# A change to a kernel

A Trainium2 kernel in raw Bass. Each change is traced through the code before it is run; then its result is given, and at the end why.

## The inputs

From the reference program:

~~~python
D_MODEL = 1024
BATCH = 1
SEQ = 128
DEPTH = 1
DEC_BATCH = 1
DEC_SEQ = 512
PAST_LEN = 128
GRID_W = 64
N_FOUR_GROUPS = 4
FOUR_GROUP = 128
FOUR_W = N_FOUR_GROUPS * FOUR_GROUP
N_HEADS = 4
HEAD_K = 128
HEAD_V = 128
HGRN_K_W = N_HEADS * HEAD_K
HGRN_V_W = N_HEADS * HEAD_V
D_FF = 2816
CHUNK = 32
N_MOD = 9
EPS = 1e-6
IN_COLS = FOUR_W + 3 * HGRN_K_W + 2 * HGRN_V_W + 2 * D_MODEL
kernel_name = "hybrid_fnet_hgrn2_macaron_diffusion_step"
_drawn_inputs = setup_inputs
def setup_inputs(seed: int = 0) -> dict:
    key = jax.random.key(seed)
    ks = jax.random.split(key, 17)
    n = jax.random.normal
    f32 = jnp.float32
    return {
        "x_prompt": n(ks[0], (BATCH, SEQ, D_MODEL), f32),
        "x_sample": n(ks[1], (DEC_BATCH, DEC_SEQ, D_MODEL), f32),
        "state_hgrn": 0.5 * n(ks[2], (DEC_BATCH, DEPTH, 2, N_HEADS, HEAD_K, HEAD_V), f32),
        "c": n(ks[3], (DEC_BATCH, D_MODEL), f32),
        "c_ctx": n(ks[4], (D_MODEL,), f32),
        "w_mod": 0.5 * D_MODEL ** -0.5 * n(ks[5], (DEPTH, D_MODEL, N_MOD * D_MODEL), f32),
        "b_mod": 0.01 * n(ks[6], (DEPTH, N_MOD * D_MODEL), f32),
        "norm_pre": 1.0 + 0.05 * n(ks[7], (DEPTH, 3, D_MODEL), f32),
        "norm_post": 1.0 + 0.05 * n(ks[8], (DEPTH, 3, D_MODEL), f32),
        "ffn_w_in": D_MODEL ** -0.5 * n(ks[9], (DEPTH, 2, D_MODEL, 2 * D_FF), f32),
        "ffn_w_out": D_FF ** -0.5 * n(ks[10], (DEPTH, 2, D_FF, D_MODEL), f32),
        "w_in": D_MODEL ** -0.5 * n(ks[11], (DEPTH, D_MODEL, IN_COLS), f32),
        "w_four": FOUR_W ** -0.5 * n(ks[12], (DEPTH, FOUR_W, D_MODEL), f32),
        "hgrn_gain": 1.0 + 0.05 * n(ks[13], (DEPTH, HGRN_V_W), f32),
        "w_hgrn": HGRN_V_W ** -0.5 * n(ks[14], (DEPTH, HGRN_V_W, D_MODEL), f32),
        "w_out": D_MODEL ** -0.5 * n(ks[15], (DEPTH, D_MODEL, D_MODEL), f32),
        "lb_logits": 0.5 * n(ks[16], (DEPTH + 1, 2, HGRN_K_W), f32),
    }
def setup_inputs(seed=0):
    import zlib
    import numpy as np
    out = dict(_drawn_inputs(seed))
    spreads = {}
    factors = {'state_hgrn': 8.0, 'norm_post': 3.451, 'hgrn_gain': 6.248}
    for name, (base, spread) in spreads.items():
        noise = np.random.default_rng([zlib.crc32(name.encode()), seed]).standard_normal(out[name].shape)
        drawn = base * np.exp(spread * noise) if base else spread * noise
        out[name] = __import__('jax').numpy.asarray(drawn.astype(out[name].dtype))
    for name, factor in factors.items():
        out[name] = (out[name] * factor).astype(out[name].dtype)
    return out
~~~

## The kernel

This version passes the check below. Parts that the changes do not touch are left out, as marked.

~~~python
import concourse.bass as bass
from concourse import mybir
P = 128
D = 1024
KT = D // P
CTX, LAT = 128, 512
T = CTX + LAT
HALF = T // 2
QT = T // 4
NCH = T // P
DFF = 2816
FT = DFF // P
# ... lines 13 to 22 left out
ALU = mybir.AluOpType
GROUP = ((0, 1, 2), (3, 4))
G_COLS = ((0, 384), (384, 640))
EARLY_PAIRS = 4
KEEP = [6, 7, 8, 9, 10]
STAGES = [
    ("in0", 2 * FT, [0, 1, 2, 11] + [0, 1, 2] * 14, False),
    ("out0A", FT, [1, 2, 0, 3], False), ("out0B", FT, [0, 4, 5, 1, 2], False),
    ("vuA", 8, [6, 1, 7, 2, 8, 0, 9, 10], False), ("vuB", 8, [6, 1, 7, 2, 8, 0, 9, 10], True),
    ("heads", 4 * NH, [1, 2, 0], False),
    ("merge", 3 * KT, [2, 0, 1], False),
    ("woA", KT, KEEP[:3] + [2, 0, 1] + KEEP[3:], False),
    ("woB", KT, KEEP[:3] + [2, 0, 1] + KEEP[3:], True),
    ("in1A", 2 * EARLY_PAIRS, KEEP[:2] + [2, 0, 1] + KEEP[2:], False),
    ("in1B", 2 * EARLY_PAIRS, KEEP[:2] + [2, 0, 1] + KEEP[2:], True),
    ("in1", 2 * (FT - EARLY_PAIRS), [2, 0, 1], False),
# ... lines 39 to 45 stand in the diff
MERGE += [("br", n) for n in range(EARLY_GATES)]
MERGE += [(kind, n) for n in range(EARLY_GATES, KT) for kind in ("ga", "gb", "br")]
# ... lines 48 to 53 stand in the diff
NLAT = 8 * HB
NF = NLAT + CTX
def plan():
    base, buf, free, order, need, fresh = {}, [], [], [], [], []
    held, landed = {}, {}
    for name, count, ring, again in STAGES:
        base[name] = len(buf)
        for n in range(count):
            i = len(buf)
            s = ring[n % len(ring)]
            buf.append(s)
            if again:
                free.append(None)
                order.append(order[i - count])
                need.append(None)
            else:
# ... lines 70 to 77 left out
    half = FT // 2
# ... lines 79 to 85 left out
    for n, after in ((0, branch), (1, branch), (2, branch), (6, base["woA"] - 1), (7, base["woA"] - 1)):
        free[base["woA"] + n] = after
    for n, after in ((0, base["woA"]), (1, base["woA"] + 1)) + tuple((n, base["in1A"] - 1) for n in (5, 6, 7)):
        free[base["in1A"] + n] = after
    return base, buf, free, order, need, fresh
def hybrid_step_kernel(nc, x_prompt, x_sample, state_hgrn, c, c_ctx, w_mod, b_mod, norm_pre, norm_post,
                       ffn_w_in, ffn_w_out, w_in, w_four, hgrn_gain, w_hgrn, w_out, lb_logits,
                       t_const, t_dft, t_mask, y_prompt, y_sample, new_state):
    BASE, BUF, FREE, ORDER, NEED, FRESH = plan()
# ... lines 95 to 97 left out
    top = [(nc.sbuf_base + 31) // 32 * 32]
    def place(name, shape, dtype, at=None):
        size = mybir.dt.size(dtype)
        for n in shape[1:]:
            size *= n
        if at is None:
            at = top[0]
            top[0] = (at + size + 31) // 32 * 32
        return nc.alloc_sbuf_tensor_at(name, shape, dtype, offset=at)
    XTOK = place("XTOK", [P, NCH, D], fp32)
    h_at = top[0]
    Hhi = place("Hhi", [P, KT, T], fp32r)
    Hlo = place("Hlo", [P, KT, T], fp32r)
    YB = place("YB", [P, KT, T], fp32, at=h_at)
    HL32 = place("HL32", [P, KT, T], fp32, at=h_at + KT * TB)
    mid_at = top[0]
    Mhi = place("Mhi", [P, FT, T], fp32r)
    Mlo = place("Mlo", [P, FT, T], fp32r)
    slab_at = [top[0] + 8192 * s for s in range(3)]
    top[0] += 3 * 8192
    TT = [place(f"TT{s}", [P, T], fp32) for s in (0, 1)]
    tt2_at = top[0]
# ... lines 120 to 125 stand in the diff
    VB = place("VB", [P, 36], fp32)
    MV = place("MV", [P, NMOD * KT, 2], fp32)
    Avec = place("Avec", [P, 3, KT, 2], fp32)
    Gvec = place("Gvec", [P, 3, KT, 2], fp32)
    LB = place("LB", [P, 5, 8], fp32)
# ... lines 131 to 136 stand in the diff
    def slab_buffer(name, at, row=P):
        step = KT * P * 4 if row == P else P * 4
        hi = place(f"{name}_hi", [P, KT, row], fp32r, at=at)
        lo = place(f"{name}_lo", [P, KT, row], fp32r, at=at + step)
        full = place(f"{name}_in", [P, KT, row], fp32, at=at + step)
        return hi[:, :, 0:P], lo[:, :, 0:P], full[:, :, 0:P]
    FIXED = [slab_buffer(f"W{s}", slab_at[s]) for s in range(3)]
    FIXED.append(slab_buffer("W3", h_at + KT * TB, T))
    FIXED += [slab_buffer(f"W{s}", tile_at(n), T) for s, n in ((4, FT + 4), (5, FT + 12))]
    KEPT = {
        "vuA": [slab_buffer(f"V{n}", tile_at(8) + 8192 * n) for n in range(5)],
        "woA": [slab_buffer(f"O{n}", at) for n, at in enumerate(
            (tile_at(20), tile_at(31), tile_at(31) + 8192, tile_at(24), tile_at(24) + 8192))],
        "in1A": [slab_buffer(f"I{n}", at) for n, at in enumerate(
            (tile_at(16), tile_at(38), tile_at(4), tile_at(4) + 8192, tile_at(4) + 2 * 8192))],
    }
    EXTRA = slab_buffer("W11", tile_at(14) - 8192)
    KEPT.update({"vuB": KEPT["vuA"], "woB": KEPT["woA"], "in1B": KEPT["in1A"]})
    W = []
    for name, count, _, _ in STAGES:
        W += [FIXED[s] if s < 6 else EXTRA if s == 11 else KEPT[name][s - 6] for s in BUF[len(W):len(W) + count]]
    JUNK = place("JUNK", [P, WIDE], fp32, at=tt2_at)
    GROW = place("GROW", [48, P], fp32, at=tt2_at)
    DFTS = place("DFTS", [P, 512], fp32, at=tt2_at)
    XH = place("XH", [P, KT, T], fp32, at=tile_at(0))
    rowsA = place("rowsA", [120, P], fp32, at=tile_at(8))
    rowsB = place("rowsB", [36, P], fp32, at=tile_at(8) + 512)
    modrow = [place(f"modrow{r}", [P, 512], fp32, at=tile_at(8) + 1024 + 2048 * r) for r in range(2)]
    late_at = [tile_at(MOD_LATE_FREE), tile_at(FT + MOD_LATE_FREE)]
    early_at = late_at[0] + 16384 + 2048
    modw = [place(f"modw{s}", [P, KT, 512], fp32, at=at)
            for s, at in enumerate((h_at + KT * TB, early_at, early_at + 16384, early_at + 2 * 16384))]
# ... lines 169 to 174 stand in the diff
    KD = place("KD", [P, 2, 2, T], fp32, at=tile_at(12))
    FD = place("FD", [P, 2, 2, T], fp32, at=tile_at(16))
    GT = place("GT", [P, NH, T], fp32, at=tile_at(20))
    AT = place("AT", [P, T], fp32, at=tile_at(24))
    UM = place("UM", [P, 2, WIDE], fp32, at=tile_at(24))
    KX = [place(f"KX{n}", [P, T], fp32, at=tile_at(25 + n)) for n in range(2)]
    OSQ = place("OSQ", [P, T], fp32, at=tile_at(27))
    ATN = place("ATN", [P, NCH, 32], fp32, at=tile_at(27))
    KTOK = place("KTOK", [P, 8, P], fp32, at=tile_at(28))
    SV = place("SV", [P, 2, 4, P], fp32, at=tile_at(28) + 4096)
    SO = place("SO", [P, 2, P], fp32, at=tile_at(28) + 8192)
    vri_at = tile_at(28) + 9216
    VRI = place("VRI", [P, 2, NF], fp32, at=vri_at)
    YF = place("YF", [P, NH, T], fp32, at=vri_at + 2 * TB)
    dft_at = vri_at + 6 * TB
    DFTL = place("DFTL", [P, 8, 512], fp32, at=dft_at)
    SGA = [place(f"SGA{n}", [P, T], fp32, at=tile_at(4 + n)) for n in range(EARLY_GATES)]
    SGB = [place(f"SGB{n}", [P, T], fp32, at=at) for n, at in enumerate((tile_at(7), vri_at, vri_at + TB))]
    Yhi = [place(f"Yhi{g}", [P, T], fp32r, at=dft_at + g * TB) for g in range(NH)]
    Ylo = [place(f"Ylo{g}", [P, T], fp32r, at=at)
           for g, at in enumerate((dft_at + 4 * TB, dft_at + 5 * TB, tile_at(16), tile_at(18)))]
    Ohi = [place(f"Ohi{g}", [P, T], fp32r, at=tile_at(24 + g)) for g in range(NH)]
    Olo = [place(f"Olo{g}", [P, T], fp32r, at=tile_at(n)) for g, n in enumerate((28, 29, 30, 17))]
    MGhi = place("MGhi", [P, KT, T], fp32r, at=tile_at(0))
    MGlo = place("MGlo", [P, KT, T], fp32r, at=tile_at(8))
    g_rows = nc.dram_tensor("g_rows", [48, P], fp32, kind="Internal").ap()
    PP = [nc.alloc_psum_tensor(f"PP{n}", [P, 2, 512], fp32) for n in range(4)]
    def bank(n):
        return PP[n // 2][:, n % 2, :]
    def quads(ap):
        return ap.rearrange("p (a b) -> p a b", b=P)
    def halves(n):
        return PP[n][:, :, 0:HALF]
    def flat(n):
        return PP[n][:, :, :].rearrange("p a b -> p (a b)")
    def near(n):
        return PP[n][:, 0, 0:NCH * 32].rearrange("p (a b) -> p a b", b=32)
    def far(n):
        return PP[n][:, 0, 0:NCH * 64].rearrange("p (a b) -> p a b", b=64)
# ... lines 214 to 218 left out
    def sem(name):
        if name not in sems:
            sems[name] = nc.alloc_semaphore(name)
        return sems[name]
# ... lines 223 to 229 left out
    def out_slabs(b):
        return KT // 2 if b == 1 else FT // 2
# ... lines 232 to 239 left out
    def y_need(b, t, blk):
        grp = int(t > 2)
        if t in (2, 4):
            return slab_done, BASE[out_stage(b, grp)] + (blk + 1) * out_slabs(b)
        return sem("y_done"), b * 6 + ((2 * blk + t) if t < 3 else 4 + blk) + 1
    def t_banks(b):
        return (2, 3) if b == 1 else (6, 7)
    def cond(t):
        return int(t > 0)
    def gains_of(t):
        return HL32[:, :, 3 * P:4 * P] if t == 0 else HL32[:, :, 4 * P:5 * P]
    def level_ap(tensor, hd, first, tokens, h):
        base = tensor[:, 0, hd % 2, first:first + tokens]
        return bass.AP(base.tensor, base.offset,
                       [[4 * T, P], [2 * h, tokens // (2 * h)], [2 * T + h, 2], [1, h]])
    def early_bank(grp, j, u):
# ... lines 256 to 261 stand in the diff
    block = block_cm.__enter__()
    @block.sync
    def _(sp):
        sp.dma_start(ident[:, :], t_const).then_inc(sem("const_in"), 16)
        sp.dma_start(rowsA[0:72, :], b_mod.rearrange("l (r q) -> (l r) q", q=P)).then_inc(sem("rows_in"), 16)
        sp.dma_start(rowsA[72:96, :], norm_pre.rearrange("l s (r q) -> (l s r) q", q=P)).then_inc(sem("rows_in"), 16)
        sp.dma_start(rowsA[96:120, :], norm_post.rearrange("l s (r q) -> (l s r) q", q=P)).then_inc(sem("rows_in"), 16)
        sp.dma_start(rowsB[0:4, :], hgrn_gain.rearrange("l (r q) -> (l r) q", q=P)).then_inc(sem("rows_in"), 16)
        sp.dma_start(rowsB[4:20, :], lb_logits.rearrange("l d (r q) -> (l d r) q", q=P)).then_inc(sem("rows_in"), 16)
        sp.dma_start(rowsB[20:28, :], c.rearrange("l (r q) -> (l r) q", q=P)).then_inc(sem("rows_in"), 16)
        sp.dma_start(rowsB[28:36, :], c_ctx.rearrange("(r q) -> r q", q=P)).then_inc(sem("rows_in"), 16)
        sp.dma_start(XTOK[:, 0, :], x_prompt[0]).then_inc(sem("x_in0"), 16)
        for t in range(1, NCH):
            sp.dma_start(XTOK[:, t, :], x_sample[0, (t - 1) * P:t * P, :]).then_inc(sem(f"x_in{t}"), 16)
        wm = w_mod[0].rearrange("(k p) n -> p k n", p=P)
        def load_early_mod(i):
            n = MOD_ROUNDS[i // 2][i % 2]
            sp.dma_start(modw[i][:, :, :], wm[:, :, n * 512:(n + 1) * 512]).then_inc(sem(f"modw_in{i}"), 16)
        def load(i, k0, kn, src):
            if FREE[i] >= 0:
                sp.wait_ge(slab_done, FREE[i] + 1)
            sp.dma_start(W[i][2][:, k0:k0 + kn, :], src).then_inc(raw_full[BUF[i]], 16)
        def load_wide(i, w, k, first_col):
            if FREE[i] >= 0:
                sp.wait_ge(slab_done, FREE[i] + 1)
            s = BUF[i]
            for kk in range(2):
                sp.dma_start(W[i][2][:, 4 * kk:4 * kk + 4, :],
                             w[:, k + kk, first_col:first_col + WIDE].rearrange("p (b c) -> p b c", c=P))\
                    .then_inc(raw_full[s], 16)
        def load_mod(i):
            s = i % 2
            sp.dma_start(modl[s][:, :, :], wm[:, :, (MOD_EARLY + i) * 512:(MOD_EARLY + i + 1) * 512])\
                .then_inc(sem(f"modl_in{s}"), 16)
# ... lines 296 to 298 left out
        def load_gains(b):
            sp.wait_ge(sem("g_out"), 16)
            sp.wait_ge(slab_done, BASE[OUT_A[b]])
            for cnd in range(2):
                src = bass.AP(g_rows.tensor, g_rows.offset + (16 * b + cnd) * P, [[0, P], [2 * P, KT], [1, P]])
                sp.dma_start(gains_of(cnd), src).then_inc(sem("g_in"), 16)
            if b == 0:
                sp.dma_start(YB[:, 0:7, tile_cols(4)], t_mask).then_inc(sem("mask_in"), 16)
# ... lines 307 to 311 left out
                    load_gains(b)
                load_wide(i + m, w, 2 * (m % n), m // n * WIDE)
        w0 = ffn_w_in[0, 0].rearrange("(k p) n -> p k n", p=P)
        def load_in0(n):
            first_col = n // 2 * P + n % 2 * DFF
            load(n, 0, KT, w0[:, :, first_col:first_col + P])
        load_early_mod(0)
        load_early_mod(1)
        for n in range(3):
            load_in0(n)
        load_early_mod(2)
        load_early_mod(3)
        load_in0(3)
        load_mod(0)
        sp.wait_ge(sem("mod_mm"), MOD_EARLY)
        load_mod(1)
# ... lines 328 to 335 stand in the diff
        load_out(0, 0, wo0)
        load_out(0, 1, wo0)
        wi = w_in[0].rearrange("(k p) n -> p k n", p=P)
        for m in range(8):
            load_wide(BASE["vuA"] + m, wi, 2 * (m % 4), (W_IN_V, 0)[m // 4])
        sp.wait_ge(sem("y_ss"), y_seq(0, 4, 1) + 1)
        sp.dma_start(DFTS[:, :], t_dft[:, 0:512]).then_inc(sem("dft_in"), 16)
        sp.dma_start(DFTL[:, :, :], t_dft[:, 512:512 + 8 * 512].rearrange("p (a b) -> p a b", b=512))\
            .then_inc(sem("dft_in"), 16)
        for hd in range(NH):
            for m, first_col in enumerate((W_IN_Q, W_IN_ZF, W_IN_ZB, W_IN_G)):
                at = first_col + hd * P
                load(BASE["heads"] + 4 * hd + m, 0, KT, wi[:, :, at:at + P])
        w4 = w_four[0].rearrange("(k p) n -> p k n", p=P)
        wh = w_hgrn[0].rearrange("(k p) n -> p k n", p=P)
        for m, (kind, n) in enumerate(MERGE):
# ... lines 352 to 364 left out
        for j in range(EARLY_PAIRS, FT):
# ... lines 366 to 369 left out
        for t in range(NCH - 1):
            sp.wait_ge(sem("x_new"), 2 * NCH + t + 1)
            dst = y_prompt[0] if t == 0 else y_sample[0, (t - 1) * P:t * P, :]
            sp.dma_start(dst, XTOK[:, t, :]).then_inc(sem("y_out"), 16)
        for half in range(2):
            cols = slice(half * WIDE, half * WIDE + WIDE)
            sp.wait_ge(sem("x_last"), half + 1)
            sp.dma_start(y_sample[0, 3 * P:4 * P, cols], XTOK[:, 4, cols]).then_inc(sem("y_out"), 16)
        sp.wait_ge(sem("y_out"), 16 * (NCH + 1))
    @block.gpsimd
    def _(pool):
# ... lines 381 to 389 left out
        for n, i in enumerate(FRESH):
# ... lines 391 to 398 left out
    def _(pe):
        mm = nc.tensor.matmul
        def passes(i, hi, lo):
            return enumerate(((W[i][0], hi), (W[i][0], lo), (W[i][1], hi)))
# ... lines 403 to 408 left out
        def slab(i, outs, x, spans, k_of=range(KT), lead=True, tail=True):
            for n, k in enumerate(k_of):
                hi, lo = x[n]
                for a, (w, src) in passes(i, hi, lo):
                    for out, (c0, c1) in zip(outs, spans):
                        m = mm(out[:, 0:c1 - c0], w[:, k, :], src[:, c0:c1],
# ... lines 415 to 417 left out
        def both(n):
            return PP[n][:, 0, :], PP[n][:, 1, :]
        h_tiles = [(Hhi[:, k, :], Hlo[:, k, :]) for k in range(KT)]
        def wide(i, hi, lo, k, tiles, bank_of, lead, tail, done=None, used_up=True):
            slab_ready(i)
            for t in tiles:
                out = quads(bank(bank_of(t)))
                for kk in range(2):
                    wh, wl = (w[:, 4 * kk:4 * kk + 4, :] for w in W[i][0:2])
                    xh, xl = hi[:, k + kk, tile_cols(t)], lo[:, k + kk, tile_cols(t)]
                    mm(out, xh, wh, start=lead and kk == 0, stop=False)
                    mm(out, xh, wl, start=False, stop=False)
                    m = mm(out, xl, wh, start=False, stop=tail and kk == 1)
# ... lines 431 to 433 left out
                m.then_inc(slab_done, 1)
        def stat(src, pr, one):
            for q in range(4):
                m = mm(PP[pr][32 * q:32 * q + 32, 0, 0:QT], one[:, 0:32], src[:, q * QT:(q + 1) * QT],
                       start=True, stop=True)
            return m
        def spread(pr):
            for q in range(4):
                at = q % 2 * QT
                m = mm(PP[pr][:, q // 2, at:at + QT], SEL[:, q, :], RQ[:, :], start=True, stop=True)
            return m
        def transpose(out, in_):
            k = in_.shape[0]
            return nc.tensor.transpose(out, in_, ident[0:k, 0:k])
        pe.wait_ge(sem("const_in"), 16)
# ... lines 449 to 455 stand in the diff
                m = mm(PP[3][32 * q:32 * q + 32, 0, :], S2[:, k, 30 - 2 * i:62 - 2 * i], w[:, k, :],
                       start=first and k < 4, stop=k >= 4, skip_group_check=not first)
            m.then_inc(sem("mod_mm"), 1)
        def early_mod(i):
            pe.wait_ge(sem(f"modw_in{i}"), 16)
            pe.wait_ge(sem("silu_c"), 2)
            if i == 2:
                pe.wait_ge(sem("modrow"), 1)
            mod_slab(modw[i], i % 2, i % 2 == 0)
        def fold_mod(i, rows):
            pe.wait_ge(sem("modrow"), i + 1)
            for q in range(4):
                at = i * P + q * 32
                m = mm(PP[3][:, 1, at:at + 32], rows[:, q * P:(q + 1) * P], ident[:, P:P + 32],
                       start=True, stop=True)
# ... lines 471 to 545 left out
        def out_banks_free(b, grp, blk):
            if b != 1:
                if grp == 0 and blk == 1:
                    pe.wait_ge(sem("gate_ready"), FT if b == 0 else 2 * FT + EARLY_PAIRS)
                elif grp == 1 and blk == 0:
                    pe.wait_ge(sem("hid_ready"), FT if b == 0 else 2 * FT + EARLY_PAIRS)
# ... lines 552 to 568 left out
            if n:
                pe.wait_ge(sem("gate_ready"), n)
            slab(i, g_outs, h_tiles, spans).then_inc(slab_done, 1)
            slab_ready(i + 1)
            if n:
                pe.wait_ge(sem("hid_ready"), n)
            slab(i + 1, u_outs, h_tiles, spans).then_inc(slab_done, 1)
        def first_slab(n, ks):
            pe.wait_ge(sem("first_lo"), FIRST_LO.index((n, ks[-1] // 4)) + 1)
            for k in ks:
                pe.wait_ge(sem("h0_ready"), k + 1)
                hi, lo = h_tiles[k]
                for a, (w, src) in passes(n, hi, lo):
                    for half in range(2):
                        m = mm(PP[n][:, half, 0:HALF], w[:, k, :], src[:, half * HALF:(half + 1) * HALF],
                               start=k == 0 and a == 0, stop=k == KT - 1 and a == 2)
# ... lines 585 to 596 stand in the diff
        early_mod(2)
        early_mod(3)
        first_slab(2, (0,))
        fold_mod(1, modrow[1])
        first_slab(2, (1, 2, 3))
        for n in range(3):
            first_slab(n, range(KT // 2, KT))
        for j in range(1, FT):
            if j == 1:
                slab_ready(3)
                pe.wait_ge(sem("hid_ready"), 1)
                slab(3, both(1), h_tiles, SPAN2).then_inc(slab_done, 1)
                late_mods(3)
            else:
                slab_ready(2 * j)
                pe.wait_ge(sem("gate_ready"), j)
# ... lines 613 to 618 left out
            if j == MOD_LATE:
                fold_mod(2, modrowl)
            if j == MOD_LATE + 2:
                pe.wait_ge(sem("mod_set"), 2)
                transpose(PP[2][0:48, 0, 0:P], Gvec[:, :, :, :].rearrange("p a b c -> p (a b c)"))\
# ... lines 624 to 626 left out
        for grp, stage in enumerate(("vuA", "vuB")):
# ... lines 628 to 649 left out
        def diagonal(hd):
# ... lines 651 to 655 left out
            for ch in range(NCH):
                for q in range(4):
                    at = ch * P + 32 * q
                    m = mm(near(pair_of(hd, 0))[32 * q:32 * q + 32, ch, :], KX[0][:, at:at + 32],
                           QD[:, 0, hd % 2, at:at + 32], start=True, stop=True)
            m.then_inc(sem("lev_mm"), 1)
        def level(hd, lev):
# ... lines 663 to 673 left out
            for ch in range(NCH):
                if lev == 7:
                    for q in range(2):
                        at, other = ch * P + 64 * q, ch * P + 64 * (1 - q)
                        m = mm(far(pair_of(hd, lev))[64 * q:64 * q + 64, ch, :], KX[lev % 2][:, at:at + 64],
                               QD[:, 1 - q, hd % 2, other:other + 64], start=True, stop=True)
                    continue
                for q in range(4):
# ... lines 682 to 684 left out
                    m = mm(near(pair_of(hd, lev))[32 * q:32 * q + 32, ch, :], KX[lev % 2][:, at:at + 32],
                           queries, start=True, stop=True)
            m.then_inc(sem("lev_mm"), 1)
        def keys_to_tokens(hd):
            pe.wait_ge(sem("k_done"), 7 * hd + 7)
            pe.wait_ge(sem("at_done"), 7 * hd + 6)
            for e, (d, ch) in enumerate(KEYS):
                m = transpose(flat(pair_of(hd, 0))[:, e * P:(e + 1) * P], KD[:, d, hd % 2, tile_cols(ch)])
            m.then_inc(sem("kT"), 1)
        def key_values(hd):
            pe.wait_ge(sem("ktok"), hd + 1)
            pe.wait_ge(sem("at_done"), 7 * hd + 7)
            for e, (d, ch) in enumerate(KEYS):
                m = mm(flat(pair_of(hd, 1))[:, e * P:(e + 1) * P], KTOK[:, e, :], VT[:, ch, tile_cols(hd)],
                       start=True, stop=True)
            m.then_inc(sem("kv_mm"), 1)
        def outputs(hd):
            pe.wait_ge(sem("sv_done"), hd + 1)
            for ch in range(NCH):
                out = flat(pair_of(hd, 0))[:, tile_cols(ch)]
                m = mm(out, VT[:, ch, tile_cols(hd)], AT[:, tile_cols(ch)], start=True, stop=ch == 0)
                if ch:
                    mm(out, SV[:, 0, ch - 1, :], QD[:, 1, hd % 2, tile_cols(ch)], start=False, stop=False)
                    m = mm(out, SV[:, 1, 4 - ch, :], QD[:, 0, hd % 2, tile_cols(ch)], start=False, stop=True)
# ... lines 709 to 716 left out
        def positions(g, part):
# ... lines 718 to 721 left out
            out = PP[1][:, part, :]
            mm(out[:, NLAT:NF], UT[:, 0, tile_cols(g)], DFTS[:, 256 + part * P:256 + (part + 1) * P],
# ... lines 724 to 727 left out
            mm(grid[:, 0::4, :], UT[:, 1, tile_cols(g)], rows(0, 0, 4), start=True, stop=True)
            mm(grid[:, 2::4, :], UT[:, 2, tile_cols(g)], rows(0, 2, 4), start=True, stop=True)
            mm(grid[:, 1::2, :], UT[:, 3, tile_cols(g)], rows(0, 1, 2), start=True, stop=False)
            m = mm(grid[:, 1::2, :], UT[:, 4, tile_cols(g)], rows(1, 1, 2), start=False, stop=True)
            if part:
                m.then_inc(sem("v_ready"), 1)
        def channels(g):
            pe.wait_ge(sem("v_re"), g + 1)
            pe.wait_ge(sem("v_im"), g + 1)
            for part in range(2):
                m = mm(PP[1][:, part, 0:NF], DFTS[:, part * P:(part + 1) * P], VRI[:, part, :], start=True, stop=True)
# ... lines 739 to 803 left out
        for m, (kind, n) in enumerate(MERGE):
# ... lines 805 to 825 left out
        for j in range(EARLY_PAIRS):
# ... lines 827 to 829 left out
            for u in range(2):
# ... lines 831 to 835 left out
                elif j > 1:
                    pe.wait_ge(sem("hid_ready" if u else "gate_ready"), FT + j - 1)
# ... lines 838 to 841 left out
        for j in range(EARLY_PAIRS):
            for u in range(2):
                i = BASE["in1B"] + 2 * j + u
                slab_ready(i)
                if j > 1:
                    pe.wait_ge(sem("hid_ready" if u else "gate_ready"), FT + EARLY_PAIRS + j - 1)
                slab(i, (bank(early_bank(1, j, u)),), h_tiles, (G_COLS[1],)).then_inc(slab_done, 1)
        for j in range(EARLY_PAIRS, FT):
            ffn_pair(BASE["in1"] + 2 * (j - EARLY_PAIRS), FT + EARLY_PAIRS + j, both(0), both(1), SPAN2)
        out_group(2, 0, Mhi, Mlo, ("mid_lo", FT + EARLY_PAIRS))
# ... lines 852 to 854 left out
    def _(act):
# ... lines 856 to 862 left out
        def after_slab(i, lag=1):
            act.wait_ge(slab_done, i + 1)
            for _ in range(2):
                if prepared[0] < len(FRESH) and FREE[FRESH[prepared[0]]] <= i - lag:
# ... lines 867 to 872 left out
        A(VA[:, :], PP[2][:, 0, 0:120], ACT.Copy).then_inc(sem("vec_evac"), 1)
        A(VB[:, :], PP[2][:, 1, 0:36], ACT.Copy).then_inc(sem("vec_evac"), 1)
        act.wait_ge(sem("vec_evac"), 2)
        A(S2[:, :, 30], VB[:, 28:36], ACT.Silu).then_inc(sem("silu_c"), 1)
        A(S2[:, :, 31], VB[:, 20:28], ACT.Silu).then_inc(sem("silu_c"), 1)
# ... lines 878 to 890 left out
        def mod_rows(slabs, rows):
            act.wait_ge(sem("mod_mm"), slabs)
            A(rows[:, :], PP[3][:, 0, :], ACT.Copy).then_inc(sem("modrow"), 1)
# ... lines 894 to 898 left out
        mod_rows(2, modrow[0])
# ... lines 900 to 904 left out
        mod_rows(MOD_EARLY, modrow[1])
# ... lines 906 to 932 left out
        def h_high_half(b, t):
            act.wait_ge(sem("x_T"), b * NCH + t + 1)
            cnd = cond(t)
            for k in range(KT // 2, KT):
                m = A(HL32[:, k, tile_cols(t)], bank(t_banks(b)[1])[:, k % 4 * P:(k % 4 + 1) * P], ACT.Identity,
                      bias=MV[:, 3 * (b + 1) * KT + k, cnd:cnd + 1], scale=Avec[:, b + 1, k, cnd:cnd + 1])
# ... lines 939 to 1008 left out
                if m == 0:
                    y_std(b, 3)
                    y_std(b, 4)
                x_square(b, 3 + m)
                x_hat(b, 3 + m)
            elif m in (4, 6):
                h_high_half(b, {4: 3, 6: 4}[m])
                h_hi(b, {4: 3, 6: 4}[m])
        def gate_out(n, outs):
            if n:
                act.wait_ge(sem("hid_ready"), n)
            A(outs[0], outs[1], ACT.Silu).then_inc(sem("gate_ready"), 1)
        def hidden_hi(n, j, c0, c1):
            act.wait_ge(sem("hid_ready"), n + 1)
            A(Mhi[:, j, c0:c1], TT[1][:, c0:c1], ACT.Copy).then_inc(sem("mid_hi"), 1)
# ... lines 1024 to 1033 stand in the diff
                act.wait_ge(sem("g_rows"), 1)
                act.dma_start(g_rows, GROW[:, :]).then_inc(sem("g_out"), 16)
        act.wait_ge(sem("g_out"), 16)
        out_group(0, 0)
        out_group(0, 1)
        for grp, stage in enumerate(("vuA", "vuB")):
            for m in range(8):
                after_slab(BASE[stage] + m)
                if grp == 0:
                    second_steps(0, m)
                if m % 4 == 3:
                    blk = m // 4
                    at = (0, 3)[blk] if grp == 0 else (0, 2)[blk] - 3
                    for t in GROUP[grp]:
                        A((VT, UT)[blk][:, t, :], bank(at + t), ACT.Copy).then_inc(sem("vu_out"), 1)
        heads = BASE["heads"]
# ... lines 1050 to 1074 left out
        def token_keys(hd):
            act.wait_ge(sem("kT"), hd + 1)
            for b in range(2):
                m = A(KTOK[:, 4 * b:4 * b + 4, :], quads(PP[pair_of(hd, 0)][:, b, :]), ACT.Copy)
            m.then_inc(sem("ktok"), 1)
        def context_states(hd):
# ... lines 1081 to 1084 left out
            A(SO[:, :, :], PP[pr][:, :, 0:P], ACT.Copy).then_inc(sem("so_ready"), 1)
# ... lines 1086 to 1093 left out
        def output_std(hd):
            act.wait_ge(sem("o_stat"), hd + 1)
            A(RQ[:, :], PP[pair_of(hd, 1)][:, 0, 0:QT], ACT.Sqrt, bias=EPS, scale=float(D // P))\
                .then_inc(sem("o_std"), 1)
        def positions_re(g):
# ... lines 1099 to 1101 left out
            A(VRI[:, 0, :], PP[1][:, 0, 0:NF], ACT.Copy).then_inc(sem("v_re"), 1)
        def channels_im(g):
            act.wait_ge(sem("yf_ready"), g + 1)
            A(VRI[:, 0, :], PP[1][:, 1, 0:NF], ACT.Copy).then_inc(sem("im_moved"), 1)
# ... lines 1106 to 1147 left out
        for m, (n, pr) in enumerate(((0, 0), (0, 1), (1, 0))):
# ... lines 1149 to 1163 left out
        for m, (kind, n) in enumerate(MERGE):
# ... lines 1165 to 1172 left out
        for stage, grp in (("in1A", 0), ("in1B", 1)):
            c0, c1 = G_COLS[grp]
            for j in range(EARLY_PAIRS):
                n = FT + grp * EARLY_PAIRS + j
# ... lines 1177 to 1181 left out
                    h_high_half(1, 4)
                    h_hi(1, 4)
        for j in range(EARLY_PAIRS, FT):
            i = BASE["in1"] + 2 * (j - EARLY_PAIRS)
            after_slab(i)
            gate_out(FT + EARLY_PAIRS + j, (two(TT[0][:, :]), halves(0)))
            after_slab(i + 1)
            hidden_hi(FT + EARLY_PAIRS + j, j, 0, T)
        out_group(2, 0)
        out_group(2, 1)
    @block.vector
    def _(dve):
        V = nc.vector
        chain = [0]
        def link(ins):
            chain[0] += 1
# ... lines 1198 to 1208 stand in the diff
        V.tensor_tensor(LB[:, 2, :], VB[:, 12:20], LB[:, 0, :], ALU.subtract).then_inc(sem("lb_max"), 1)
        dve.wait_ge(sem("lb_exp"), 1)
        link(V.tensor_tensor(LB[:, 0, :], LB[:, 1, :], LB[:, 2, :], ALU.add))
        link(V.reciprocal(LB[:, 2, :], LB[:, 0, :]))
        link(V.tensor_tensor(LB[:, 3, :], LB[:, 1, :], LB[:, 2, :], ALU.mult))
        link(V.tensor_scalar(LB[:, 4, :], LB[:, 3, :], -1.0, 1.0, ALU.mult, ALU.add))
        dve.wait_ge(sem("x0_sd"), 1)
        V.reciprocal(ST[:, 7, :], ST[:, 6, :]).then_inc(sem("x0_r"), 1)
        for t in range(NCH):
            dve.wait_ge(sem("x0_T"), t + 1)
            V.tensor_copy(XH[:, :, tile_cols(t)], quads(flat(t % 3))).then_inc(sem("x0_feat"), 1)
        def mod_vectors(block_at, slabs):
            t0, step = 4 * slabs[0], 4 * (slabs[1] - slabs[0])
            span = slice(t0, 4 * slabs[-1] + 4)
            def groups(ap):
                return bass.AP(ap.tensor, ap.offset, [ap.ap[0], [step * ap.ap[1][0], len(slabs)], [ap.ap[1][0], 4]])
            for cnd in range(2):
                sums = PP[3][:, 1, block_at:block_at + P].rearrange("p (q i c) -> p i q c", q=4, c=2)
                link(V.tensor_tensor(groups(MV[:, span, cnd]), sums[:, 0:len(slabs), :, cnd], groups(VA[:, span]),
                                     ALU.add))
        def gains(b, pre_part, post_part, k0=0, k1=KT):
            for cnd in range(2):
                sc = MV[:, (3 * b + 1) * KT + k0:(3 * b + 1) * KT + k1, cnd]
                gt = MV[:, (3 * b + 2) * KT:(3 * b + 3) * KT, cnd]
                pre = VA[:, 72 + b * KT + k0:72 + b * KT + k1]
                post = VA[:, 96 + b * KT:96 + (b + 1) * KT]
                if pre_part:
                    link(V.scalar_tensor_tensor(Avec[:, b, k0:k1, cnd], sc, 1.0, pre, ALU.add, ALU.mult))
                if post_part:
                    link(V.scalar_tensor_tensor(Gvec[:, b, :, cnd], gt, 1.0 if b == 1 else 0.5, post,
                                                ALU.mult, ALU.mult))
        def first_affine(k):
            for cnd, t0, t1 in ((0, 0, CTX), (1, CTX, T)):
                m = V.tensor_scalar(HL32[:, k, t0:t1], XH[:, k, t0:t1], Avec[:, 0, k, cnd:cnd + 1],
                                    MV[:, k, cnd:cnd + 1], ALU.mult, ALU.add)
# ... lines 1244 to 1257 left out
        def y_gain(b, t, blk):
            dve.wait_ge(sem("g_in"), 32 * (b + 1))
            dve.wait_ge(sem("y_ss"), y_seq(b, t, blk) + 1)
            V.tensor_tensor(YB[:, 4 * blk:4 * blk + 4, tile_cols(t)], quads(bank(y_bank(b, t, blk))),
                            gains_of(t)[:, 4 * blk:4 * blk + 4, :], ALU.mult).then_inc(sem("y_g"), 1)
        def y_sum(b, t):
            dve.wait_ge(sem("y_ss"), y_seq(b, t, 1) + 1)
            V.tensor_tensor(ST[:, 2, t:t + 1], ST[:, 0, t:t + 1], ST[:, 1, t:t + 1], ALU.add)\
                .then_inc(sem("y_sum"), 1)
        def x_add(b, t):
            dve.wait_ge(sem("y_sd"), b * NCH + t + 1)
            link(V.reciprocal(ST[:, 4, t:t + 1], ST[:, 3, t:t + 1]))
            dve.wait_ge(sem("y_g"), y_seq(b, t, 1) + 1)
            V.scalar_tensor_tensor(quads(XTOK[:, t, :]), YB[:, :, tile_cols(t)], ST[:, 4, t:t + 1],
                                   quads(XTOK[:, t, :]), ALU.mult, ALU.add).then_inc(sem("x_new"), 1)
        def x_add_last():
            dve.wait_ge(sem("y_sd"), 3 * NCH)
            link(V.reciprocal(ST[:, 4, 4:5], ST[:, 3, 4:5]))
            dve.wait_ge(sem("y_g"), y_seq(2, 4, 1) + 1)
            for half in range(2):
                ks, cols = slice(4 * half, 4 * half + 4), slice(half * WIDE, half * WIDE + WIDE)
                V.scalar_tensor_tensor(quads(XTOK[:, 4, cols]), YB[:, ks, tile_cols(4)], ST[:, 4, 4:5],
                                       quads(XTOK[:, 4, cols]), ALU.mult, ALU.add).then_inc(sem("x_last"), 1)
# ... lines 1281 to 1283 left out
        def h_affine(b, t):
            dve.wait_ge(sem("x_T"), b * NCH + t + 1)
            cnd = cond(t)
            for k in range(KT // 2):
                m = V.tensor_scalar(HL32[:, k, tile_cols(t)], bank(t_banks(b)[0])[:, k * P:(k + 1) * P],
                                    Avec[:, b + 1, k, cnd:cnd + 1], MV[:, 3 * (b + 1) * KT + k, cnd:cnd + 1],
                                    ALU.mult, ALU.add)
# ... lines 1291 to 1346 left out
            else:
                y_gain(2, 3, 1)
                y_sum(2, 3)
                x_add(2, 3)
                y_sum(2, 4)
                y_gain(2, 4, 1)
                x_add_last()
        def hidden(n, j, c0, c1, u):
            dve.wait_ge(sem("gate_ready"), n + 1)
            if n:
                dve.wait_ge(sem("mid_hi"), n)
                dve.wait_ge(sem("mid_lo"), n)
            if c1 - c0 == T:
                V.tensor_tensor(two(TT[1][:, :]), two(TT[0][:, :]), u, ALU.mult).then_inc(sem("hid_ready"), 1)
            else:
                V.tensor_tensor(TT[1][:, c0:c1], TT[0][:, c0:c1], u, ALU.mult).then_inc(sem("hid_ready"), 1)
# ... lines 1363 to 1373 stand in the diff
                gains(2, True, True)
                V.memset(LB[:, 0, 0:1], 0.0).then_inc(sem("mod_set"), 2)
        dve.wait_ge(sem("mask_in"), 16)
        for q in range(4):
            part = slice(32 * q, 32 * q + 32)
            m = V.tensor_copy(near_mask[part, :, :], YB[part, 0:NEAR, 4 * P + 32 * q:4 * P + 32 * q + 32])
        link(m)
        first_group(0)
        x_scale(0, 3)
        x_scale(0, 4)
        h_affine(0, 3)
        h_low(0, 3)
        h_affine(0, 4)
        h_low(0, 4)
        def mix_tiles():
            dve.wait_ge(sem("vu_out"), 10)
            for a in range(2):
                V.tensor_tensor(UM[:, a, :], UT[:, 1 + a, :], UT[:, 3 + a, :], ALU.add)
                m = V.tensor_tensor(UT[:, 3 + a, :], UT[:, 1 + a, :], UT[:, 3 + a, :], ALU.subtract)
            link(m)
            V.tensor_tensor(UT[:, 1, :], UM[:, 0, :], UM[:, 1, :], ALU.add)
# ... lines 1395 to 1401 left out
        def gated(h, m, dst):
# ... lines 1403 to 1405 left out
            V.tensor_tensor(two(dst), two(TT[0][:, :]), halves(0), ALU.mult).then_inc(sem("tt0_free"), 1)
        def gate_and_keys(h, d):
            dve.wait_ge(sem("t_ready"), 4 * h + d + 2)
            at = d * NH + h
            link(V.tensor_scalar(FD[:, 1 - d, h % 2, :], TT[1 - d][:, :], LB[:, 4, at:at + 1], LB[:, 3, at:at + 1],
                                 ALU.mult, ALU.add))
            V.tensor_scalar(KD[:, d, h % 2, :], FD[:, 1 - d, h % 2, :], -1.0, 1.0, ALU.mult, ALU.add)\
                .then_inc(sem("tt0_free" if d else "tt1_free"), 1)
        def scale_keys(hd, lev):
# ... lines 1415 to 1418 left out
            V.tensor_tensor(blocks(KD, hd, 0, h, 0), blocks(KD, hd, 0, h, 0), totals(hd, 1, h, 1), ALU.mult)
            V.tensor_tensor(blocks(KD, hd, 1, h, 1), blocks(KD, hd, 1, h, 1), totals(hd, 0, h, 0), ALU.mult)\
                .then_inc(sem("k_done"), 1)
        def scale_queries(hd, lev):
# ... lines 1423 to 1425 left out
            V.tensor_tensor(blocks(QD, hd, 0, h, 0), blocks(QD, hd, 0, h, 0), totals(hd, 0, h, 1), ALU.mult)
            V.tensor_tensor(blocks(QD, hd, 1, h, 1), blocks(QD, hd, 1, h, 1), totals(hd, 1, h, 0), ALU.mult)\
# ... lines 1428 to 1430 left out
            V.tensor_tensor(tot[:, :, :, 0], tot[:, :, :, 0], tot[:, :, :, h], ALU.mult).then_inc(sem("f_done"), 1)
# ... lines 1432 to 1450 left out
        def first_queries(hd):
            dve.wait_ge(sem("lev_mm"), 8 * hd + 1)
            V.tensor_tensor(QD[:, 0, hd % 2, :], QD[:, 0, hd % 2, :], FD[:, 0, hd % 2, :], ALU.mult)\
                .then_inc(sem("q_done"), 1)
        def carry_states(hd):
# ... lines 1456 to 1459 left out
            for e in range(3):
                V.scalar_tensor_tensor(SV[:, 0, e + 1, :], SV[:, 0, e, :],
                                       FD[:, 1, hd % 2, (e + 1) * P:(e + 1) * P + 1],
                                       kv[:, (e + 1) * P:(e + 2) * P], ALU.mult, ALU.add)
                m = V.scalar_tensor_tensor(SV[:, 1, e + 1, :], SV[:, 1, e, :],
                                           FD[:, 0, hd % 2, (4 - e) * P:(4 - e) * P + 1],
                                           kv[:, (7 - e) * P:(8 - e) * P], ALU.mult, ALU.add)
                if e < 2:
                    link(m)
                else:
                    m.then_inc(sem("sv_done"), 1)
        def output_gated(hd):
            dve.wait_ge(sem("o_sq"), hd + 1)
            V.scalar_tensor_tensor(GT[:, hd, :], flat(pair_of(hd, 0))[:, 0:T], VB[:, hd:hd + 1], GT[:, hd, :],
                                   ALU.mult, ALU.mult).then_inc(sem("o_gated"), 1)
            dve.wait_ge(sem("o_std"), hd + 1)
            V.reciprocal(RQ[:, :], RQ[:, :]).then_inc(sem("o_rstd"), 1)
        def output_norm(hd):
            dve.wait_ge(sem("o_spread"), hd + 1)
            dve.wait_ge(sem("o_gated"), hd + 1)
            V.tensor_tensor(two(GT[:, hd, :]), two(GT[:, hd, :]), halves(pair_of(hd, 0)), ALU.mult)\
                .then_inc(sem("o_full"), 1)
        def positions_im(g):
# ... lines 1483 to 1485 left out
            V.tensor_copy(VRI[:, 1, :], PP[1][:, 1, 0:NF]).then_inc(sem("v_im"), 1)
        def fourier_out(g):
            dve.wait_ge(sem("im_moved"), g + 1)
            re, im = PP[1][:, 0, :], VRI[:, 0, :]
            grid = [x[:, 0:NLAT].rearrange("p (a b) -> p a b", b=HB) for x in (re, im)]
            out = YF[:, g, CTX:T].rearrange("p (a b) -> p a b", b=64)
            V.tensor_tensor(YF[:, g, 0:CTX], re[:, NLAT:NF], im[:, NLAT:NF], ALU.add)
            V.tensor_tensor(out[:, :, 0:HB], grid[0], grid[1], ALU.add)
            row = out[:, 0, 63:64]
            V.tensor_tensor(bass.AP(row.tensor, row.offset, [row.ap[0], [-1, 31]]),
# ... lines 1496 to 1499 left out
        for h in range(NH):
# ... lines 1501 to 1515 left out
            V.tensor_tensor(QD[:, 1, h % 2, :], QD[:, 0, h % 2, :], FD[:, 1, h % 2, :], ALU.mult)
# ... lines 1517 to 1524 left out
            V.tensor_tensor(KX[0][:, :], KD[:, 0, h % 2, :], KD[:, 1, h % 2, :], ALU.add).then_inc(sem("ks_ready"), 1)
# ... lines 1526 to 1557 left out
        for m, (kind, n) in enumerate(MERGE):
# ... lines 1559 to 1563 left out
            V.tensor_tensor(two(a[:, :]), two(a[:, :]), halves(branch_banks(n)[0]), ALU.mult)\
                .then_inc(sem("branch_a"), 1)
            V.tensor_tensor(two(b[:, :]), two(b[:, :]), halves(branch_banks(n)[1]), ALU.mult)\
# ... lines 1567 to 1571 left out
            V.tensor_tensor(TT[2][:, :], a[:, :], b[:, :], ALU.add).then_inc(sem("mg_ready"), 1)
# ... lines 1573 to 1593 left out
        def early_hidden(grp, j):
            c0, c1 = G_COLS[grp]
            dve.wait_ge(slab_done, BASE[("in1A", "in1B")[grp]] + 2 * j + 2)
            hidden(FT + grp * EARLY_PAIRS + j, j, c0, c1, bank(early_bank(grp, j, 1))[:, 0:c1 - c0])
# ... lines 1598 to 1605 left out
        for j in range(EARLY_PAIRS, FT):
            dve.wait_ge(slab_done, BASE["in1"] + 2 * (j - EARLY_PAIRS) + 2)
            hidden(FT + EARLY_PAIRS + j, j, 0, T, halves(1))
# ... lines 1609 to 1613 left out
def _tables():
# ... lines 1615 to 1621 left out
    row, col = t // 64, t % 64
    turn_lat = 2 * np.pi * ((8 * (row[:, None] * row[None, :] % 8) + col[:, None] * col[None, :] % 64) % 64) / 64
# ... lines 1624 to 1628 left out
def kernel(**inputs):
# ... lines 1630 to 1635 left out
    feed = [(name, _np.ascontiguousarray(inputs[name])) for name in _INS] + list(_tables().items())
# ... lines 1637 to 1639 left out
    for i, shape in enumerate(_OUTS):
# ... lines 1641 to 1644 left out
~~~

## The check

Each version is built for the chip and then run in the instruction-level simulator with its race detector on. The run must end, and the outputs must be finite and agree with the reference within bounds. A version can fail by a data race, a semaphore race, a deadlock, NaN or inf, wrong values, a read of memory that it has not written, or a refusal by the build. The simulator fills memory that was never written with NaN and refuses most reads of bytes that still belong to an earlier tile.

## Change 1, to the kernel above

~~~diff
--- before.py
+++ after.py
@@ -39,7 +39,7 @@
     ("out1A", FT, [2, 0, 1, 3], False), ("out1B", FT, [1, 4, 5, 2, 0], False),
 ]
 MOD_ROUNDS = ((0, 2), (1, 3))
-MOD_AFTER = [3, 5, 6] + list(range(7, 28, 2))
+MOD_AFTER = [3, 4]
 EARLY_GATES = 3
 LAST = 3
 MERGE = [(kind, n) for n in range(EARLY_GATES) for kind in ("ga", "gb")]
@@ -48,6 +48,7 @@
 MOD_EARLY = 4
 MOD_LATE = NMOD * D // 512 - MOD_EARLY
 MOD_LATE_FREE = MOD_LATE
+MOD_PE = len(MOD_AFTER)
 KEYS = [(0, 0), (0, 1), (0, 2), (0, 3), (1, 0), (1, 2), (1, 3), (1, 4)]
 HB = 33
 NEAR = 5
@@ -120,6 +121,7 @@
     TT.append(place("TT2", [P, T], fp32))
     ident = place("ident", [P, P + 32], fp32)
     ones_d = place("ones_d", [P, 32], fp32)
+    sel_at = top[0]
     SEL = place("SEL", [P, 4, P], fp32)
     RQ = place("RQ", [P, QT], fp32)
     VA = place("VA", [P, 120], fp32)
@@ -131,6 +133,7 @@
     ST = place("ST", [P, 8, NCH], fp32)
     spare = place("spare", [P, 4], fp32)
     near_mask = place("near_mask", [P, NEAR, 32], u8)
+    ONE = place("ONE", [P, 62], fp32)
     assert top[0] <= nc.sbuf_usable_end, (top[0], nc.sbuf_usable_end)
     def tile_at(n):
         return mid_at + n * TB
@@ -169,6 +172,9 @@
     modl = [place(f"modl{s}", [P, KT, 512], fp32, at=late_at[s]) for s in (0, 1)]
     modrowl = place("modrowl", [P, 512], fp32, at=late_at[0] + 16384)
     S2 = place("S2", [P, KT, 62], fp32, at=late_at[1] + 16384)
+    MSUM = [[place(f"MSUM{a}{cnd}", [P, 512], fp32, at=at) for cnd, at in enumerate(ats)] for a, ats in enumerate((
+        (late_at[0] + 16384 + 2048, late_at[1] + 16384 + 2048), (tt2_at, sel_at),
+        (tile_at(12), tile_at(12) + 2048), (tile_at(FT + 12), tile_at(FT + 12) + 2048)))]
     VT = place("VT", [P, NCH, WIDE], fp32, at=tile_at(0))
     UT = place("UT", [P, NCH, WIDE], fp32, at=tile_at(4))
     QD = place("QD", [P, 2, 2, T], fp32, at=tile_at(8))
@@ -256,6 +262,10 @@
         return ((4, 0), (6, 2))[grp][j % 2] + u
     def branch_banks(n):
         return (0, 1) if n == 1 else (2, 3)
+    def mod_set(i):
+        return MSUM[(2, 0)[(i - MOD_PE) // 2 % 2] + i % 2]
+    def mod_added(i):
+        return MOD_EARLY + (i + 1 if i < MOD_PE else MOD_PE + (i - MOD_PE) // 2 + 1)
     def pair_of(hd, lev):
         return 2 + (hd + lev) % 2
     block_cm = nc.Block()
@@ -328,8 +338,11 @@
         late = 2
         for n in range(4, 2 * FT):
             load_in0(n)
-            while late < MOD_LATE and FREE[n] >= MOD_AFTER[late - 2]:
-                sp.wait_ge(sem("mod_mm"), MOD_EARLY + late - 1)
+            while late < MOD_LATE and FREE[n] >= (MOD_AFTER[late - 2] if late < 2 + MOD_PE else 2 * late - 3):
+                if late < 2 + MOD_PE:
+                    sp.wait_ge(sem("mod_mm"), mod_added(late - 2))
+                else:
+                    sp.wait_ge(sem("mod_sum"), late - 1 - MOD_PE)
                 load_mod(late)
                 late += 1
         wo0 = ffn_w_out[0, 0].rearrange("(k p) n -> p k n", p=P)
@@ -449,7 +462,7 @@
         pe.wait_ge(sem("rows_in"), 16 * 7)
         transpose(PP[2][:, 0, 0:120], rowsA[:, :]).then_inc(sem("vec_T"), 1)
         transpose(PP[2][:, 1, 0:36], rowsB[:, :]).then_inc(sem("vec_T"), 1)
-        pe.wait_ge(sem("ones_set"), 2)
+        pe.wait_ge(sem("ones_set"), 1)
         def mod_slab(w, i, first=False):
             for k in range(KT):
                 q = k % 4
@@ -585,12 +598,20 @@
             if ks[-1] == KT - 1:
                 m.then_inc(slab_done, 1)
         def late_mods(n):
-            for i in range(MOD_LATE):
+            for i in range(MOD_PE):
                 if MOD_AFTER[i] == n:
                     pe.wait_ge(sem(f"modl_in{i % 2}"), 16 * (i // 2 + 1))
                     if i == 0:
                         pe.wait_ge(sem("modrow"), 2)
                     mod_slab(modl[i % 2], i, i == 0)
+            for i in range(MOD_PE, MOD_LATE, 2):
+                if n == 2 * (i + 2):
+                    pe.wait_ge(sem("mod_sum"), i + 2 - MOD_PE)
+                    for q in range(4):
+                        row = 2 * (i + q // 2) + q % 2
+                        m = mm(PP[3][32 * q:32 * q + 32, 0, :], ONE[:, 30 - row:62 - row],
+                               mod_set(i + q // 2)[q % 2][:, :], start=False, stop=True, skip_group_check=True)
+                    m.then_inc(sem("mod_mm"), 1)
         for k in range(KT // 2):
             first_slab(0, (k,))
             first_slab(1, (k,))
@@ -1024,10 +1045,10 @@
         for j in range(FT):
             after_slab(2 * j)
             gate_out(j, (two(TT[0][:, :]), halves(2 if j == 1 else 0)))
+            if j == MOD_LATE:
+                mod_rows(mod_added(MOD_LATE - 1), modrowl)
             after_slab(2 * j + 1)
             hidden_hi(j, j, 0, T)
-            if j == MOD_LATE - 1:
-                mod_rows(MOD_EARLY + MOD_LATE, modrowl)
             if j == MOD_LATE + 2:
                 act.wait_ge(sem("g_T"), 1)
                 A(GROW[:, :], PP[2][0:48, 0, 0:P], ACT.Copy).then_inc(sem("g_rows"), 1)
@@ -1198,11 +1219,9 @@
             ins.then_inc(sem("dve_chain"), 1)
             dve.wait_ge(sem("dve_chain"), chain[0])
         V.memset(S2[:, :, :], 0.0).then_inc(sem("s2_zero"), 1)
+        link(V.memset(ONE[:, :], 0.0))
+        V.memset(ONE[:, 30:31], 1.0)
         V.memset(ones_d[:, :], 1.0 / D).then_inc(sem("ones_set"), 1)
-        link(V.memset(SEL[:, :, :], 0.0))
-        for q in range(4):
-            m = V.memset(SEL[32 * q:32 * q + 32, q, :], 1.0 / 32)
-        m.then_inc(sem("ones_set"), 1)
         dve.wait_ge(sem("vec_evac"), 2)
         link(V.tensor_tensor(LB[:, 0, :], VB[:, 4:12], VB[:, 12:20], ALU.max))
         link(V.tensor_tensor(LB[:, 1, :], VB[:, 4:12], LB[:, 0, :], ALU.subtract))
@@ -1363,11 +1382,34 @@
             dve.wait_ge(sem("mid_hi"), n + 1)
             V.tensor_tensor(Mlo[:, j, c0:c1], TT[1][:, c0:c1], Mhi[:, j, c0:c1].bitcast(fp32), ALU.subtract)\
                 .then_inc(sem("mid_lo"), 1)
+        summed = [0]
+        def mod_sum(i):
+            dve.wait_ge(sem(f"modl_in{i % 2}"), 16 * (i // 2 + 1))
+            if i >= MOD_PE + 4:
+                dve.wait_ge(sem("mod_mm"), mod_added(i - 4))
+            for k in range(KT):
+                for cnd in range(2):
+                    w, weight, acc = modl[i % 2][:, k, :], S2[:, k, 30 + cnd:31 + cnd], PP[2][:, cnd, :]
+                    if k == 0:
+                        m = V.tensor_scalar(acc, w, weight, S2[:, 0, 0:1], ALU.mult, ALU.add)
+                    else:
+                        dve.wait_ge(sem("mod_part"), summed[0] - 1)
+                        m = V.scalar_tensor_tensor(acc if k < KT - 1 else mod_set(i)[cnd][:, :], w, weight, acc,
+                                                   ALU.mult, ALU.add)
+                    if k < KT - 1:
+                        m.then_inc(sem("mod_part"), 1)
+                        summed[0] += 1
+            m.then_inc(sem("mod_sum"), 1)
         for j in range(FT):
             dve.wait_ge(slab_done, 2 * j + 2)
             hidden(j, j, 0, T, halves(1))
+            if MOD_PE <= j + 1 < MOD_LATE:
+                mod_sum(j + 1)
             if j == MOD_LATE:
                 dve.wait_ge(sem("mod_fold"), 3)
+                link(V.memset(SEL[:, :, :], 0.0))
+                for q in range(4):
+                    V.memset(SEL[32 * q:32 * q + 32, q, :], 1.0 / 32)
                 mod_vectors(2 * P, range(MOD_EARLY, MOD_EARLY + MOD_LATE))
                 gains(0, False, True)
                 gains(1, True, True)
~~~

### Trace

1. The diff in order.
 - `MOD_AFTER = [3, 4]`, `MOD_PE = 2`. With 9 modulation vectors, `MOD_LATE` = 18 - 4 = 14.
 - `sel_at` names the SEL bytes. `ONE` [P, 62] fp32 is added. `MSUM` has four sets of two [P, 512] fp32 tiles.
 - `mod_set(i)` and `mod_added(i)` are index helpers.
 - SP: late loads 4 to 13 wait on `mod_sum` and use a new threshold.
 - PE: the `ones_set` wait drops to 1. `late_mods` does slabs 0 and 1 as before, then adds pair matmuls of ONE against MSUM into PP[3] bank 0.
 - ACT: `mod_rows` moves from the end of j = 13 to the middle of j = 14.
 - DVE: ONE is set at the start and SEL at j = 14. `mod_sum(i)` runs at j = i - 1 in PP[2], using semaphores `mod_part` and `mod_sum`.

2. Space. In bytes: XTOK 20480, H 40960, M 112640, slabs 24576, three TT 7680, ident 640, ones_d 128, SEL 2048, RQ 640, VA 480, VB 160, MV 576, Avec and Gvec 384, LB 160, ST 160, spare 32, near_mask 160, ONE 256. The sum is 212160, against about 208 KiB = 212992, plus an unseen small base. It fits with up to 832 bytes left.

3. Placement of MSUM, with TB = 2560.
 - `late_at[0]` is tile 14. modl0 is tiles 14 to 20.4, modrowl reaches 21.2, and MSUM[0][0] reaches exactly 22.0.
 - `late_at[1]` is tile 36. S2 takes 1984 bytes at 42.4, and MSUM[0][1] is 43.2 to 44.0, the end of Mlo.
 - MSUM[2] is tile 12 to 13.6, inside W11 (tile 14 minus 8192 bytes). Only slab 3 uses W11. `mod_sum(2)` follows `dve.wait_ge(slab_done, 4)`, so W11 is dead.
 - MSUM[3] is tile 34 to 35.6, which is Mlo[12] and Mlo[13].

4. Does a hidden tile overwrite a sum that is still needed? Sets alternate: i = 2,3 use 2,3; i = 4,5 use 0,1; i = 10,11 use 2,3; i = 12,13 use 0,1. PE reads i = 10,11 in `late_mods(24)`, before slab 25. Mhi[12] is written only after `hidden(12)`, which waits for slab_done 26. PE matmuls complete in order, so those bytes are free. MSUM[0] is read at n = 28, far before j = 21.

5. Set reuse. `mod_sum(6)` waits for `mod_added(2)` = 4 + 2 + 0 + 1 = 7. PE reaches 7 after the pair i = 2 at n = 8. `mod_sum(13)` waits for `mod_added(9)` = 4 + 2 + 3 + 1 = 10, the pair i = 8 at n = 20. The writes are ordered after the reads.

6. Is SEL missed while its bytes hold sums? SEL's printed reader is `spread`, seen in use for the head norms. DVE writes SEL at j = 14 after `mod_fold` 3. PE raises that after the pair i = 12 has read MSUM[1][1], so the WAR is ordered. `link` separates the zero fill from the four quadrant fills. MSUM[1][0] on TT2 ends before GROW, written after j = 16.

7. SP counts. From n = 7, `FREE[n]` = n - 3. At n = 7 loads 2 and 3 go out, after mod_mm 5 and 6. At n = 8, load 4 waits for mod_sum 1, the read of load 2. At n = 26, load 13 waits for mod_sum 10, the read of load 11. `modl_in1` then reaches 16 * 7, the value `mod_sum(13)` waits for.

8. Can this stop? `mod_sum(i)` stands behind `hidden(i - 1)`. While DVE waits for load i, PE can still run slabs 2i and 2i + 1, which need `gate_ready` i and `hid_ready` i. Load i follows slab load 2i + 1, or n = 7 for the first two, whose freeing slab is already reachable. PE at n = 2(i + 2) waits for mod_sum i, which `mod_sum(i + 1)` supplies at j = i. At n = 28 it waits for 12 of 12 calls. No cycle appears.

9. ACT waits for `mod_added(13)` = 4 + 2 + 5 + 1 = 12. PE supplies 4 early, 2 direct and 6 pairs = 12, the last just after slab 28. ACT waits after `gate_out(14)`, and `fold_mod(2, modrowl)` follows at j = 14. This closes.

10. Values. ONE has 1.0 in column 30, so `ONE[:, 30 - row:62 - row]` puts it at position row. Row 4 gives 26:58 and row 27 gives 3:35, both inside 62. Four sums go to the four quadrants, and the fold adds the quadrants. Slab 0 started the bank in every quadrant, so start=False adds. S2 columns 30 and 31 hold the two conditions, and `S2[:, 0, 0:1]` remains 0.

11. Operands. `scalar_tensor_tensor` has one tensor from SBUF, one from PSUM and an SBUF [P, 1] scalar. The Trainium skill's PSUM page allows at most one PSUM tensor input, and this has exactly one. Writes to PSUM are fp32. PP[2] was last the j = 1 gate; `hidden(1)` waits for gate_ready 2, so ACT has left it. PE next uses it at j = 16 after `mod_set`.

12. The chain inside `mod_sum`. k = 0: cnd 0 makes increment 1 and cnd 1 makes 2. k = 1, cnd 0 has summed = 2 and waits for 1; it increments to 3. k = 1, cnd 1 has summed = 3 and waits for 2. Each meets its own accumulator's predecessor. Middle, k = 4: cnd 0 waits for 7 and cnd 1 for 8, matching the k = 3 increments 7 and 8.

13. Last trip, k = 7. After k = 6, summed = 14: cnd 0 made 13 and cnd 1 made 14. k = 7, cnd 0 waits for 13, correct. It is not counted, because `if k < KT - 1: m.then_inc(sem("mod_part"), 1)` excludes it. So k = 7, cnd 1 also computes `summed[0] - 1` = 13. It reads `PP[2][:, 1, :]`, whose last write is increment 14.

14. Does anything else cover increment 14? Between them stands only k = 7, cnd 0, which waits for 13 and signals nothing. The `modl_in` and `mod_mm` waits come before k = 0. The first later wait that covers 14 is in the next call, too late. The write of bank 1 and its read are unordered by any semaphore, in all 12 calls.

15. Is same-engine order enough? The Trainium skill's VectorE page says DRAIN does not make a same-engine read-after-write safe; it also reports that one intervening DVE op removed the stale read in its measurement. Here one op intervenes, so the silicon value may well be right. A detector of ordering looks for the semaphore, though. Printed dependent DVE pairs use `link` or a wait, and this chain itself waits at distance two for every k from 1 to 6.

16. Neighbouring WARs. The next call's k = 0 overwrites banks read by k = 7, behind the `mid_hi` wait of the `hidden` between them. mod_sum sits on the last op of the call, as other printed loops signal on the last of several ops.

17. Weighing. Layout, totals, values and progress close. The one fault is the k = 7, cnd 1 read of PP[2] bank 1 with a threshold of 13 where 14 is needed. It is first met in `mod_sum(2)`, at j = 1. The forecast is a data race report, with some chance that the detector accepts the intervening operation.

Verdict before the run: it fails with a data race (chance of passing: 27 in 100).

### Result

The version failed with a data race.

~~~text
RaceCondition: Single-core race (core 0)
READ(PP2) without proper synchronization with prior op WRITE(PP2) which is DVE instruction #67, but this READ is only synchronized with DVE instructions through #66.
Prior Instruction I-12874 : DVE TensorScalarPtr wait:S[mod_part]>=12 out=[dt.float32@PP2_set+512:[[1024, 128], [1, 512]]] in=[dt.float32@modl0_151_set+3072:[[4096, 128], [1, 512]], dt.float32@S2_154_set+403:[[496, 128], [1, 1]], dt.float32@PP2_set+512:[[1024, 128], [1, 512]]] op0=AluOpType.mult reverse0=False op1=AluOpType.add reverse1=False apply_transpose=False is_tensor_scalar_addr=False is_scalar_tensor_tensor=True is_tensor_tensor_scan=False negate_second_output=False  update:S[mod_part]++1
Current Instruction I-12878 : DVE TensorScalarPtr wait:S[mod_part]>=13 out=[dt.float32@MSUM21_160_set:[[512, 128], [1, 512]]] in=[dt.float32@modl0_151_set+3584:[[4096, 128], [1, 512]], dt.float32@S2_154_set+465:[[496, 128], [1, 1]], dt.float32@PP2_set+512:[[1024, 128], [1, 512]]] op0=AluOpType.mult reverse0=False op1=AluOpType.add reverse1=False apply_transpose=False is_tensor_scalar_addr=False is_scalar_tensor_tensor=True is_tensor_tensor_scan=False negate_second_output=False  update:S[mod_sum]++1
~~~

## Trying a fix

Steps 13 and 14 found this. The current instruction I-12878 (k = 7, cnd 1) reads PP2+512 under `mod_part` >= 13, while I-12874's write there makes increment 14. The threshold must count the uncounted cnd 0 operation of the last k; no other printed chain shares the slip.

~~~diff
--- before.py
+++ after.py
@@ -1394,5 +1394,5 @@
                         m = V.tensor_scalar(acc, w, weight, S2[:, 0, 0:1], ALU.mult, ALU.add)
                     else:
-                        dve.wait_ge(sem("mod_part"), summed[0] - 1)
+                        dve.wait_ge(sem("mod_part"), summed[0] - (1 if k < KT - 1 else 1 - cnd))
                         m = V.scalar_tensor_tensor(acc if k < KT - 1 else mod_set(i)[cnd][:, :], w, weight, acc,
                                                    ALU.mult, ALU.add)
~~~

At k = 7 the waits become 13 for cnd 0 and 14 for cnd 1, each the last writer of its bank; later calls add 14 to both. Every counted increment has been issued before its wait, so no deadlock arises. Totals and space stay as they were. The remaining risk is a fault hidden behind this first report, such as an MSUM overlap with a left-out user of TT2 or SEL bytes. Chance of passing: 84 in 100.

The patched version passed the check.

The run confirms the threshold of 14 for the last read of bank 1, and it met none of the overlaps the forecast feared; the patched version was not run on a chip. The patch cures the fault: the read now waits for its own accumulator's write. Cnd 0 still waits for 13, so no order beyond the need is added, the distance-two overlap stays for k = 1 to 6, and no part of the change is given up.

## Why change 1 failed

The rule comes from the check's message: a VectorE read needs a wait or an explicit drain that covers the earlier VectorE write of its bytes. A running count minus one gives that only while every operation between write and read counts. Before the change, `mod_slab` summed these slabs on PE into PP[3], so this VectorE chain did not exist.

On a chip (not run), likely only the checker objects. The VectorE page says DRAIN is no fence, but that one intervening DVE op removed the stale read in its measurements. One such op stands here; this PSUM form is not among those the page names.

The trace in hindsight. The forecast was right. Steps 13 and 14 decided it.

Step 8 is false in "Load i follows slab load 2i + 1": `FREE[n] >= 2 * late - 3` with `FREE[n]` = n - 3 gives n = 2i, as with load 4 at n = 8 and load 13 at n = 26 in step 7. Its finding of no cycle survives.

Step 14 is false in "The first later wait that covers 14 is in the next call": the next trip's `hidden` first waits for `mid_hi`, which ACT raises after the `hid_ready` of a VectorE operation later than increment 14, and after the twelfth call there is no next call. That wait too comes after the read, so the step's conclusion stands.

Steps 4 and 9 rest in part on left-out lines for where `late_mods` stands within a pair. The patched version's pass settles, for the simulator, the doubts on space, MSUM reuse, progress and values. Step 15's doubt about the intervening operation is settled for the checker only.

To carry over. When interleaved accumulation chains on VectorE wait for a running count minus one, run the last trip by hand: an operation left out of the count makes the next wait one too low for its own accumulator.
